# A change to a kernel

A Trainium2 kernel in raw Bass. Each change is traced through the code before it is run; then its result is given, and at the end why.

## The inputs

From the reference program:

~~~python
D_MODEL = 1024
BATCH = 1
SEQ = 256
DEPTH = 2
CHUNK = 64
Q_BLOCK = 128
PLE_DIM = 256
D_FF = 2816
CONV_DIM = 512
CONV_GROUPS = 8
CONV_K = 3
N_HEADS = 8
NOPE_DIM = 128
ROPE_DIM = 64
V_DIM = 128
Q_LORA = 384
KV_LORA = 256
ROPE_THETA = 10000.0
EPS = 1e-6
QK_DIM = NOPE_DIM + ROPE_DIM
ATTN_SCALE = QK_DIM ** -0.5
IN_SPLITS = (CONV_DIM, CONV_DIM, CONV_DIM, Q_LORA, KV_LORA, ROPE_DIM, D_MODEL, D_MODEL)
IN_COLS = sum(IN_SPLITS)
HEAD_DIM = 64
ATTN_WIDTH = D_MODEL // 2
ATTN_HEADS = ATTN_WIDTH // HEAD_DIM
KV_HEADS = 2
GROUP = ATTN_HEADS // KV_HEADS
IDX_HEADS = 16
IDX_DIM = 64
INDEX_TOPK = 256
CONV_WIDTH = D_MODEL // 4
CONV_KERNEL = 31
POOL_WIDTH = D_MODEL // 4
POOL_GROUPS = 4
POOL_GROUP_DIM = POOL_WIDTH // POOL_GROUPS
POOL_WINDOWS = (2, 4, 8, 16)
POOL_PAD = max(POOL_WINDOWS)
MIX_WIDTH = ATTN_WIDTH + CONV_WIDTH + POOL_WIDTH
D_FF_2 = 4 * D_MODEL
ROPE_THETA_2 = 500000.0
ROPE_DIM_2 = HEAD_DIM // 4
MAX_POS_OFFSET = 1024
NORM_EPS = 1e-6
LN_EPS = 1e-5
def setup_inputs(seed=0):
    out = dict(first_inputs(seed))
    for name, value in second_inputs(seed + 1).items():
        if name != "x":
            out[name + "_2"] = value
    return out
def setup_inputs(seed=0):
    import zlib
    import numpy as np
    out = dict(_drawn_inputs(seed))
    spreads = {}
    factors = {'q_norm': 3.255, 'kv_norm': 2.881, 'conv_ln_b_2': 4.396}
    for name, (base, spread) in spreads.items():
        noise = np.random.default_rng([zlib.crc32(name.encode()), seed]).standard_normal(out[name].shape)
        drawn = base * np.exp(spread * noise) if base else spread * noise
        out[name] = __import__('jax').numpy.asarray(drawn.astype(out[name].dtype))
    for name, factor in factors.items():
        out[name] = (out[name] * factor).astype(out[name].dtype)
    return out
~~~

## The kernel

This version passes the check below. Parts that the changes do not touch are left out, as marked.

~~~python
import math
from contextlib import ExitStack
import numpy as np
import concourse.bass as bass
from concourse import mybir
F32 = mybir.dt.float32
F32R = mybir.dt.float32r
I32 = mybir.dt.int32
ALU = mybir.AluOpType
ACT = mybir.ActivationFunctionType
AX_X = mybir.AxisListType.X
P = 128
T = 256
TB = T // P
D = 1024
KD = D // P
# ... lines 17 to 36 left out
HEADS = 8
PAIRS = HEADS // 2
# ... lines 39 to 119 left out
    return (CHUNK_AT[here] + c) % RING
def owner(here, c):
    at = CHUNK_AT[here] + c
    for block, layer in ALL:
        if CHUNK_AT[block, layer] <= at < CHUNK_AT[block, layer] + len(CHUNKS[block]):
            return (block, layer), at - CHUNK_AT[block, layer]
def chunk_shape(here, c):
    (block, _), c = owner(here, c)
    return CHUNKS[block][c]
F1, A1, B1, C1, E1 = 0, 33, 36, 42, 43
D1, GC1, E2 = (E1 + 3, E1 + 4, E1 + 6, E1 + 7), E1 + 5, E1 + 8
W1 = 66
F2 = W1 + 4
P1 = F2 + 32
G1 = F2 + 34
QK2, A2, G2_IN, KV2, P2, Q2, PW2, M2 = 0, 2, 3, 7, 8, 9, 14, 16
QI2 = (None, 4, 5, 6)
WO2_POOL, WO2_LOW, WO2_HIGH, WO2_CONV = 11, 12, 13, 15
INDEX_HEADS = (12, 0, 4, 8)
G2 = M2 + 32
def up_chunk(j):
    return M2 + (2 * j - 3 if j >= 3 else j)
def down_chunk(j):
    return M2 + (2 * j + 4 if j < MLP_STEPS - 3 else MLP_STEPS + j)
U1 = dict(f1=0, a=22, b=25, c=32, e=33, w=84, vec=88, p=89, f2=90, proj=112, gate=116)
UNITS1 = 120
def e_units():
    names = []
    for hp in range(PAIRS):
        names += [(name, hp) for name in ("qn", "qr", "k", "rot", "v")]
        names += [("pt0", hp - 1), ("pt1", hp - 1)] if hp else []
        names += [("gm", hp)]
        names += [("o", hp - 1)] if hp else [("d", 0), ("d", 1)]
        names += [("sc0", hp), ("sc1", hp)] + ([] if hp else [("gc", 1), ("d", 2), ("d", 3)])
    names += [("pt0", PAIRS - 1), ("pt1", PAIRS - 1), ("o", PAIRS - 1), ("gc", 2), ("gc", 3)]
    at = U1["e"] + len(names)
    out = {name: U1["e"] + i for i, name in enumerate(names)}
    out["gc", 0] = U1["c"]
    assert at == U1["w"]
    return out
UE = e_units()
def units_2():
    names = [("qk", 0), ("qk", 1), "a", "g", "kit", ("qit", 0)]
# ... lines 163 to 169 stand in the diff
    names += ["p"] + [("proj", i) for i in range(4)] + [("gate", i) for i in range(4)]
    return {n: i for i, n in enumerate(names)}
U2 = units_2()
UNITS2 = len(U2)
assert UNITS1 % WORK == 0 and UNITS2 % WORK == 0
class Signal:
    def __init__(self, sem, one, two, tokens=0, before=0, between=0):
        self.sem, self.tokens = sem, tokens
        self.names = {1: one if isinstance(one, list) else None, 2: two if isinstance(two, list) else None}
        self.per = {1: len(one) if isinstance(one, list) else one, 2: len(two) if isinstance(two, list) else two}
        self.base = {0: 0, 1: before, 15: before + DEPTH * self.per[1]}
        self.base[2] = self.base[15] + between
        self.base[3] = self.base[2] + DEPTH * self.per[2]
        self.made = {1: 0, 2: 0}
    def after(self, here, event):
        block, layer = here
# ... lines 186 to 189 left out
    def at(self, here, event):
        return self.sem, self.after(here, event)
    def event(self, here, name):
        names = self.names[here[0]]
        at = self.made[here[0]]
# ... lines 195 to 200 left out
        self.per = {1: one, 2: two}
# ... lines 202 to 204 left out
    def at(self, here, unit):
        block, layer = here
        return self.of(unit), (self.base[block] + layer * self.per.get(block, 0) + unit) // WORK + 2
def heads_of(name):
    return [(name, h) for h in range(HEADS)]
def build(nc, ins, out):
    with ExitStack() as ctx:
        def sb(name, shape, dt=F32):
            return ctx.enter_context(nc.sbuf_tensor(name, shape, dt))
        def semaphore(name):
            return ctx.enter_context(nc.semaphore(name))
# ... lines 216 to 232 left out
        ka = sb("ka", [P, 2, 3, T], F32R)
        kb = sb("kb", [P, 2, 3, T], F32R)
# ... lines 235 to 306 left out
        py = cut(fa, 5788, 2, T)
        taps = (cs[:, 0:2, :], cs[:, 2:4, :], av)
        sq_pre = cut(fa, 4156, KD, T)
        idx = fa[:, 6300:6684]
# ... lines 311 to 318 left out
        qih, qil = cut(ra, 2048, 2, 2, T), cut(ra, 3072, 2, 2, T)
        qh, ql = cut(ra, 4096, 4, T), cut(ra, 5120, 4, T)
# ... lines 321 to 328 left out
        acc = ctx.enter_context(nc.psum_tensor("acc", [P, NB, 512], F32))
        work = ctx.enter_context(nc.psum_tensor("work", [P, WORK, 512], F32))
        sums = acc[:, 0, :].rearrange("p (a t) -> p a t", a=2)
# ... lines 332 to 335 left out
        def bank(unit):
            return work[:, unit % WORK, :]
# ... lines 338 to 343 left out
        unit_ready = Signal(semaphore("unit_ready"), UNITS1, UNITS2, before=4)
# ... lines 345 to 349 left out
        dot_ready = Signal(semaphore("dot_ready"), 0, 12)
        relu_done = Signal(semaphore("relu_done"), 0, 12)
        dot_taken = Signal(semaphore("dot_taken"), 0, 12)
# ... lines 353 to 379 left out
        part_2 += [("pt", 0), "pool"] + [("pt", hd) for hd in range(1, 6)] + ["ota", ("pt", 6), ("pt", 7), "otb", "ly", "pw", "p"]
# ... lines 381 to 385 left out
        vec_out = Signal(semaphore("vec_out"),
# ... lines 387 to 392 left out
                         + [x for hd in range(HEADS) for x in [("rinv", hd)] + ([("max", hd + 2)] if hd + 2 < HEADS else [])
# ... lines 394 to 488 left out
        def norm_rows(engine, name, layer, at, n, lead=False, slot=0):
# ... lines 490 to 504 left out
        def _(sp):
            for half in range(2):
                at = slice(half * 512, half * 512 + 512)
                sp.dma_start(x_sb[:, :, at], ins["x"][0, :, at].rearrange("(b p) d -> p b d", p=P)).then_inc(x_full[half], 16)
            def load(block, layer, c):
# ... lines 510 to 513 left out
                if at >= RAWS:
                    sp.wait_ge(lo_done.sem, at - RAWS + 1)
                    sp.sem_inc(slots_free, 1)
                sp.dma_start(dst, src).then_inc(raw_full[at % RAWS], 16)
            def rows_2(layer):
                at = DEPTH + layer
                def rows(*args, **more):
                    norm_rows(sp, *args, **more)
                rows("norm_mix_pre_2", layer, V2_PRE, 8, slot=at)
                rows("norm_mix_post_2", layer, V2_MIXPOST, 8, slot=at)
                rows("norm_mlp_pre_2", layer, V2_MLPPRE, 8, slot=at)
                rows("norm_mlp_post_2", layer, V2_MLPPOST, 8, slot=at)
                rows("conv_dw_2", layer, V2_DW, 62, lead=True, slot=at)
                rows("conv_b_2", layer, V2_CB, 2, slot=at)
                rows("conv_ln_g_2", layer, V2_LG, 2, slot=at)
                rows("conv_ln_b_2", layer, V2_LB, 2, slot=at)
                rows("pool_scale_2", layer, V2_PS, 2, slot=at)
# ... lines 531 to 534 left out
            for layer in range(DEPTH):
                here = (1, layer)
                if layer:
                    sp.wait_ge(*unit_taken.at((1, layer - 1), U1["p"]))
                    sp.sem_inc(slots_free, 1)
# ... lines 540 to 544 left out
                else:
                    sp.wait_ge(vec_ready.sem, 3)
                    sp.sem_inc(slots_free, 1)
# ... lines 548 to 551 left out
            for layer in range(DEPTH):
# ... lines 553 to 555 left out
                sp.sem_inc(slots_free, 1)
# ... lines 557 to 560 left out
                sp.sem_inc(slots_free, 1)
# ... lines 562 to 565 left out
            for i, (tb, at, n) in enumerate(parts):
# ... lines 567 to 576 left out
        def _(gp):
            gp.memset(vrow[:, :, :], 0.0).then_inc(start_rows, 1)
            gp.memset(pw[:, :, :], 0.0)
            gp.memset(ka[:, :, :, :].bitcast(F32), 0.0)
            gp.memset(kb[:, :, :, :].bitcast(F32), 0.0)
            gp.memset(vp[:, :, :, :, :].bitcast(F32), 0.0)
            gp.memset(zero_r[:, :].bitcast(F32), 0.0).then_inc(zeroed, 1)
            for i, name in enumerate(("positions", "positions_2")):
                gp.dma_start(fa[:, 7176 + 256 * i:7432 + 256 * i].bitcast(I32),
                             ins[name].to_broadcast([P, T])).then_inc(start_full, 16)
            for layer in range(DEPTH):
# ... lines 588 to 600 left out
                gp.sem_inc(gp_turn, 1)
# ... lines 602 to 608 left out
                gp.sem_inc(gp_turn, 1)
# ... lines 610 to 613 left out
                for i, (dst, src) in enumerate(sums_of):
                    gp.wait_ge(pool_step.sem, pool_step.after(here, 2 * i))
                    by, rows = 2 ** i, slice(64 * (i % 2), 64 * (i % 2) + 64)
# ... lines 617 to 619 left out
                    gp.tensor_tensor(py[rows, i // 2, :], dst[rows, i // 2, POOL_PAD:], rcnt[rows, i // 2, :],
# ... lines 621 to 626 left out
        def _(act):
# ... lines 628 to 719 left out
            for layer in range(DEPTH):
# ... lines 721 to 754 left out
                act.activation(ka[0:64, 0, 0, :], kr1[0:64, :], ACT.Copy)
                act.activation(kb[64:128, 0, 0, :], kr1[0:64, :], ACT.Copy).then_inc(part_hi.event(here, "kr"), 1)
# ... lines 757 to 764 left out
                def probs_hi(hp):
                    for hd in range(2):
                        u = UE[f"pt{hd}", hp]
                        hi_of_unit(here, u, (f"pt{hd}", hp), pth[:, hd, :], bank(u)[:, 0:384])
                def output_hi(hp):
                    hi_of_unit(here, UE["o", hp], ("o", hp), oh, bank2(UE["o", hp]))
                for hp in range(PAIRS):
# ... lines 772 to 793 left out
                    for hd in range(2):
                        act.wait_ge(vec_out.sem, vec_out.after(here, ("max", 2 * hp + hd)))
                        for tb, (a, n) in enumerate(((0, P), (P, T))):
# ... lines 797 to 866 left out
            for layer in range(DEPTH):
# ... lines 868 to 877 left out
                def relus(c):
                    for i in range(3):
                        act.wait_ge(*dot_ready.at(here, 3 * c + i))
                        act.activation(acc[:, 1 + i, :], acc[:, 1 + i, :], ACT.Relu).then_inc(relu_done.sem, 1)
# ... lines 882 to 899 left out
                def pe_taps():
                    act.wait_ge(*pe_taps_done.at(here, 0))
                    act.wait_ge(*tap_added.at(here, LAST_TAP - 3))
                    act.activation(taps[(LAST_TAP - 1) % 3], acc[:, 3, :].rearrange("p (a t) -> p a t", a=2),
                                   ACT.Copy).then_inc(taps_made.sem, 1)
                def index_queries(c):
                    hi_of_unit(here, U2["qit", c], ("qit", c), qih[:, c % 2, :, :], bank2(U2["qit", c]))
# ... lines 907 to 921 left out
                act.activation(ka[0:64, 0, 2, :], bank(U2["kit"])[0:64, 0:T], ACT.Copy)
                act.activation(kb[64:128, 0, 2, :], bank(U2["kit"])[64:128, 0:T], ACT.Copy).then_inc(part_hi.event(here, "kit"), 1)
# ... lines 924 to 966 left out
                act.activation(ka[0:64, 0, 0:2, :], bank2(U2["kt"])[0:64, :, :], ACT.Copy)
                act.activation(kb[64:128, 0, 0:2, :], bank2(U2["kt"])[64:128, :, :], ACT.Copy).then_inc(part_hi.event(here, "kt"), 1)
                hi_of_unit(here, U2["qt", 0], ("qt", 0), qh[:, 0:2, :], bank2(U2["qt", 0]))
# ... lines 970 to 973 left out
                hi_of_unit(here, U2["qt", 1], ("qt", 1), qh[:, 2:4, :], bank2(U2["qt", 1]))
                def exps(hd):
                    act.wait_ge(*vec_out.at(here, ("max", hd)))
                    for tb, (a, n) in enumerate(((0, P), (P, T))):
# ... lines 978 to 991 left out
                for hd in range(HEADS):
                    if hd + 1 < HEADS:
                        exps(hd + 1)
                    u = U2["pt", hd]
                    hi_of_unit(here, u, ("pt", hd), pt2h[:, hd % 2, :], bank(u)[:, 0:384])
# ... lines 997 to 1023 left out
                output(HEADS - 1)
# ... lines 1025 to 1038 left out
                def squares_of_acc(first):
                    for b in range(NB):
                        act.wait_ge(*acc_done.at(here, first + b))
                        src = acc[:, b, :].rearrange("p (a t) -> p a t", a=2)
# ... lines 1043 to 1092 left out
                if layer == DEPTH - 1:
                    act.wait_ge(last_half, 1)
                    act.activation(gate[:, 3, 0, :], acc[:, 1, 0:T], ACT.Sigmoid).then_inc(last_half, 1)
# ... lines 1096 to 1104 left out
        def _(v):
            made = [0]
            def chain(here, *instructions):
                instructions[-1].then_inc(step, 1)
                made[0] += 1
                v.wait_ge(step, made[0])
# ... lines 1111 to 1147 left out
            def norm_lo(here, n, gain, banks=range(NB), x=None, rows=None):
                hi, lo = x or (xh, xl)
                for k in rows or range(2 * banks[0], 2 * banks[-1] + 2):
# ... lines 1151 to 1156 left out
            def fold(here, event):
                v.wait_ge(*sq_ready.at(here, event + NB - 1))
                chain(here, v.tensor_tensor(sq[:, 0:4, :], sq[:, 0:4, :], sq[:, 4:8, :], ALU.add))
                chain(here, v.tensor_tensor(sq[:, 0:2, :], sq[:, 0:2, :], sq[:, 2:4, :], ALU.add))
# ... lines 1161 to 1168 left out
            def ffn(here, f, u, name, use, following, x=None, third=None):
# ... lines 1170 to 1199 left out
                for b in range(NB):
                    v.wait_ge(acc_done.sem, acc_done.after(here, use * NB + b))
                    v.scalar_tensor_tensor(h[:, 2 * b:2 * b + 2, :], acc[:, b, :].rearrange("p (a t) -> p a t", a=2), 0.5,
# ... lines 1203 to 1211 left out
            def masked_scores(here, unit, slot, s, bias, scale, name, how=ALU.add):
# ... lines 1213 to 1216 left out
                for tb, (a, n) in enumerate(((0, P), (P, T))):
# ... lines 1218 to 1220 left out
            def normalised(here, slot, p, name):
                v.wait_ge(act_out.sem, act_out.after(here, ("exp", name)))
                chain(here, v.reciprocal(small[:, 20 + 2 * slot:22 + 2 * slot], small[:, 16 + 2 * slot:18 + 2 * slot]))
                for tb, (a, n) in enumerate(((0, P), (P, T))):
# ... lines 1225 to 1227 left out
            for i in range(WORK):
                v.sem_inc(unit_taken.of(i), 1)
            v.sem_inc(acc_taken.sem, NB)
            start = (0, 0)
            def rope_angles():
# ... lines 1233 to 1235 left out
                chain(start, v.tensor_copy(turns[:, 0, :], pos[:, 0:T]), v.tensor_copy(turns[:, 1, :], pos[:, T:2 * T]))
                for i in range(2):
                    last = v.tensor_scalar(cs[:, 2 * i, :], turns[:, i, :], consts[:, C_COL + i:C_COL + i + 1], None, ALU.mult)
                chain(start, last)
# ... lines 1240 to 1242 left out
                chain(start, v.tensor_scalar(turns, a0, 1.0 / TWO_PI, magic, ALU.mult, ALU.add))
                chain(start, v.tensor_scalar(turns, turns, magic, None, ALU.subtract))
                for part in TWO_PI_PARTS:
                    chain(start, v.scalar_tensor_tensor(a0, turns, -part, a0, ALU.mult, ALU.add))
                chain(start, v.tensor_scalar(a1, a0, PI_BELOW, -PI_BELOW, ALU.min, ALU.max))
                chain(start, v.tensor_scalar(a0, a0, TWO_PI / 4, None, ALU.add))
                chain(start, v.tensor_scalar(turns, a0, PI_BELOW, TWO_PI, ALU.is_gt, ALU.mult))
                chain(start, v.tensor_tensor(a0, a0, turns, ALU.subtract))
# ... lines 1251 to 1256 left out
            v.tensor_copy(vecs[:, 0, :], acc[:, 1, 0:P]).then_inc(vec_ready.sem, 1)
            cos1, sin1 = (cs[:, i, :] for i in range(2))
            for layer in range(DEPTH):
# ... lines 1260 to 1283 left out
                chain(here, v.memset(z[:, :, 0:2], 0.0))
# ... lines 1285 to 1292 left out
                chain(here, v.tensor_tensor(kr1, kr1, kr2, ALU.add))
# ... lines 1294 to 1307 left out
                v.tensor_tensor(ka[0:64, 1, 0, :], kr1[0:64, :], ka[0:64, 0, 0, :].bitcast(F32), ALU.subtract)
                v.tensor_tensor(kb[64:128, 1, 0, :], kr1[0:64, :], ka[0:64, 0, 0, :].bitcast(F32), ALU.subtract).then_inc(
                    part_lo.event(here, "kr"), 1)
                for i in range(2, 4):
# ... lines 1312 to 1314 left out
                    chain(here, v.tensor_tensor(z[:, t:t + 2, 2:2 + T], z[:, t:t + 2, 2:2 + T], cg[:, t:t + 2, :], ALU.mult))
                    next_lo(here, B1 + i)
                for j in range(3):
# ... lines 1318 to 1323 left out
                    chain(here, last)
# ... lines 1325 to 1332 left out
                def conv_gate(i):
                    v.wait_ge(act_out.sem, act_out.after(here, ("gconv", i)))
                    chain(here, v.tensor_tensor(merged[:, 2 * i:2 * i + 2, :], merged[:, 2 * i:2 * i + 2, :],
# ... lines 1336 to 1346 left out
                def probs_lo(hp):
                    for hd in range(2):
                        u = UE[f"pt{hd}", hp]
                        lo_of_unit(here, u, (f"pt{hd}", hp), ptl[:, hd, :], bank(u)[:, 0:384], pth[:, hd, :])
# ... lines 1351 to 1353 left out
                for hp in range(PAIRS):
# ... lines 1355 to 1389 left out
                    for hd in range(2):
                        masked_scores(here, UE[f"sc{hd}", hp], hd, s_sb, mask1, SCALE1, 2 * hp + hd)
# ... lines 1392 to 1413 left out
                for b in range(NB):
                    v.wait_ge(acc_done.sem, acc_done.after(here, NB + b))
                    v.tensor_tensor(mt[:, b, :, :], acc[:, b, :].rearrange("p (a t) -> p a t", a=2),
# ... lines 1417 to 1453 left out
                if layer == DEPTH - 1:
                    final = vecs[:, 1, V1_FINAL:V1_FINAL + KD]
                    v.memset(joint[:, 24:25], EPS * EPS)
                    chain(here, v.tensor_tensor(joint[:, 0:8], final, vecs[:, 2, V2_PRE:V2_PRE + KD], ALU.mult),
                          v.tensor_tensor(joint[:, 16:24], final, final, ALU.mult))
                    chain(here, v.tensor_scalar(joint[:, 16:24], joint[:, 16:24], EPS, None, ALU.add))
# ... lines 1460 to 1465 left out
                def gate_product(i):
                    v.wait_ge(act_out.sem, act_out.after(here, ("gate", i)))
                    chain(here, v.tensor_tensor(gate[:, i, :, :], gate[:, i, :, :], pp[:, 2 * i:2 * i + 2, :], ALU.mult))
# ... lines 1469 to 1500 left out
            for layer in range(DEPTH):
                here = (2, layer)
                def rope(view, heads, name):
                    n = (P, TB, heads, 16)
                    a, b = (x[:, 0:TB * heads * 16].rearrange("p (a b n) -> p a b n", a=TB, b=heads) for x in (rope_a, rope_b))
                    cos, sin = (rope_cs[:, i, :, :].rearrange("p (a o) n -> p a o n", o=1) for i in range(2))
                    v.tensor_tensor(a, view[:, :, :, 0:16], cos.to_broadcast(n), ALU.mult)
                    v.tensor_tensor(b[:, :, :, 0:8], view[:, :, :, 8:16], sin[:, :, :, 0:8].to_broadcast([P, TB, heads, 8]), ALU.mult)
                    chain(here, v.tensor_tensor(b[:, :, :, 8:16], view[:, :, :, 0:8],
                                                sin[:, :, :, 8:16].to_broadcast([P, TB, heads, 8]), ALU.mult))
                    v.tensor_tensor(view[:, :, :, 0:16], a, b, ALU.add).then_inc(vec_out.event(here, ("rope", name)), 1)
                def rope_unit(unit, name, heads=4):
                    ready(here, U2[unit])
                    rope(bank2(U2[unit])[:, :, 0:heads * 64].rearrange("p a (b n) -> p a b n", b=heads), heads, name)
                def index_queries(c):
                    u = U2["qit", c]
                    lo_of_unit(here, u, ("qit", c), qil[:, c % 2, :, :], bank2(u), qih[:, c % 2, :, :])
                def final_norm(banks):
                    for b in banks:
                        for k in (2 * b, 2 * b + 1):
                            last = v.scalar_tensor_tensor(h[:, k, :], h[:, k, :], column((1, 1), V1_FINAL + k),
                                                          rstd[:, 1, :], ALU.mult, ALU.mult)
                        last.then_inc(h_new.sem, 1)
                def weighted(c):
                    for i in range(3):
# ... lines 1526 to 1532 stand in the diff
                            else:
                                last = v.scalar_tensor_tensor(dst, src, wi[:, tb, hd:hd + 1], dst, ALU.mult, ALU.add)
                            chain(here, last)
                        v.sem_inc(dot_taken.sem, 1)
                def values_lo():
                    v.wait_ge(part_hi.sem, part_hi.after(here, "kd"))
                    for tb in range(TB):
                        last = v.scalar_tensor_tensor(vp[:, 1, tb, :, 64:128],
                                                      bank2(U2["kv"])[:, tb, P:2 * P].rearrange("p (g n) -> p g n", g=2),
                                                      rstd_col[:, tb:tb + 1], vp[:, 0, tb, :, 64:128].bitcast(F32),
                                                      ALU.mult, ALU.subtract)
                    last.then_inc(unit_taken.of(U2["kv"]), 1)
                next_lo(here, QK2)
                v.wait_ge(*col_ready.at(here, 0))
                chain(here, v.reciprocal(rstd_col, std_col))
                for tb in range(TB):
                    ready(here, U2["qk", tb])
                    last = v.tensor_scalar(wi[:, tb, :], bank(U2["qk", tb])[:, 320:336], rstd_col[:, tb:tb + 1], IDX_SCALE,
                                           ALU.mult, ALU.mult)
                chain(here, last)
                rope(work[:, U2["qk", 0] % WORK:U2["qk", 0] % WORK + 2, 0:320].rearrange("p a (b n) -> p a b n", b=5), 5, "qk")
                if layer == 0:
                    v.wait_ge(std_ready.sem, std_ready.after(mid, 0))
                    v.reciprocal(rstd[:, 0, :], std[:, 0, :]).then_inc(rstd_ready.sem, 1)
# ... lines 1557 to 1569 left out
                v.tensor_tensor(ka[0:64, 1, 2, :], kit[0:64, 0:T], ka[0:64, 0, 2, :].bitcast(F32), ALU.subtract)
                v.tensor_tensor(kb[64:128, 1, 2, :], kit[64:128, 0:T], kb[64:128, 0, 2, :].bitcast(F32), ALU.subtract).then_inc(
# ... lines 1572 to 1585 left out
                chain(here, v.tensor_tensor(work_a, idx, causal, ALU.add))
                def keys_lo():
                    v.wait_ge(part_hi.sem, part_hi.after(here, "kt"))
                    kt = bank2(U2["kt"])
                    v.tensor_tensor(ka[0:64, 1, 0:2, :], kt[0:64, :, :], ka[0:64, 0, 0:2, :].bitcast(F32), ALU.subtract)
                    v.tensor_tensor(kb[64:128, 1, 0:2, :], kt[64:128, :, :], kb[64:128, 0, 0:2, :].bitcast(F32), ALU.subtract).then_inc(
                        unit_taken.of(U2["kt"]), 1)
                def queries_lo(i):
                    u = U2["qt", i]
                    lo_of_unit(here, u, ("qt", i), ql[:, 2 * i:2 * i + 2, :], bank2(u), qh[:, 2 * i:2 * i + 2, :])
                src, dst = work_a, work_b
                for r in range(TOPK // 8):
                    spans = [(slice(P * tb, P * tb + P * (tb + 1)), small[:, 64 + 8 * tb:72 + 8 * tb]) for tb in range(TB)]
                    for span, top in spans:
                        last = v.max(top, src[:, span])
                    chain(here, last)
# ... lines 1602 to 1614 left out
                    chain(here, v.memset(small[:, 26:27], 0.0))
                    src, dst = dst, src
                chain(here, v.scalar_tensor_tensor(idx, work_a, PICKED, causal, ALU.subtract, ALU.subtract))
# ... lines 1618 to 1627 left out
                for hd in range(2):
                    masked_scores(here, U2["sc", hd], hd % 2, s2_sb, idx, SCALE2, hd, ALU.subtract)
                queries_lo(1)
                lo_part(here, "pooly", pyl, py, pyh)
                for hd in range(HEADS):
                    rinv(hd)
                    u = U2["pt", hd]
                    if hd + 2 < HEADS:
                        masked_scores(here, U2["sc", hd + 2], hd % 2, s2_sb, idx, SCALE2, hd + 2, ALU.subtract)
                    lo_of_unit(here, u, ("pt", hd), pt2l[:, hd % 2, :], bank(u)[:, 0:384], pt2h[:, hd % 2, :])
# ... lines 1638 to 1655 left out
                    if hd == 6:
# ... lines 1657 to 1660 left out
                        v.sem_inc(unit_taken.of(U2["mean"]), 1)
# ... lines 1662 to 1676 left out
                def copy_of_acc(squares, b):
                    v.wait_ge(*sq_ready.at(here, squares + b))
                    v.tensor_copy(ob[:, 2 * b:2 * b + 2, :], acc[:, b, :].rearrange("p (a t) -> p a t", a=2)).then_inc(
                        acc_taken.sem, 1)
                def fold_of_three(squares):
                    for b in range(1, NB - 1):
                        v.wait_ge(*sq_ready.at(here, squares + b))
                        chain(here, v.tensor_tensor(sq[:, 0:2, :], sq[:, 0:2, :], sq[:, 2 * b:2 * b + 2, :], ALU.add))
                    v.tensor_tensor(sq[:, 0, :], sq[:, 0, :], sq[:, 1, :], ALU.add).then_inc(post_folded.sem, 1)
                def post_norm(name, squares, gain, following, x=None):
# ... lines 1687 to 1702 left out
                    chain(here, scaled_row(0))
                    v.tensor_tensor(h[:, 0, :], h[:, 0, :], ob[:, 0, :], ALU.add).then_inc(first_row.sem, 1)
                    scaled_bank_done(scaled_row(1))
                    norm_lo(here, *following, rows=(0,), x=x)
                    wait_scaled()
                    v.tensor_tensor(h[:, 1, :], h[:, 1, :], ob[:, 1, :], ALU.add).then_inc(h_new.sem, 1)
                    for b in range(1, NB):
# ... lines 1710 to 1715 left out
                        norm_lo(here, *following, rows=(1,) if b == 1 else (2 * b - 2, 2 * b - 1), x=x)
# ... lines 1717 to 1719 left out
                    if name == "mixpost":
                        v.sem_inc(unit_taken.of(U2["mix"]), 1)
# ... lines 1722 to 1766 left out
                def gated_half(a, ready_at):
                    v.wait_ge(*ready_at)
                    chain(here, v.tensor_tensor(gate[:, 3, a, :], gate[:, 3, a, :], pp2[:, 6 + a, :], ALU.mult))
                    return v.tensor_tensor(h[:, 6 + a, :], h[:, 6 + a, :], gate[:, 3, a, :], ALU.add)
                for i in range(2, 4):
# ... lines 1772 to 1777 left out
                    if layer == DEPTH - 1 and i == 2:
                        for tb in range(TB):
                            v.wait_ge(out_ready, tb + 1)
                            v.tensor_copy(out_sb[:, tb, 0:512], acc[:, 2 * tb, :]).then_inc(out_rows, 1)
                        v.wait_ge(out_ready, 3)
                        v.tensor_copy(out_sb[:, :, 512:768], acc[:, 3, :].rearrange("p (a t) -> p a t", a=2)).then_inc(out_rows, 1)
                next_lo(here, G2 + 4)
                if layer < DEPTH - 1:
                    fold((2, 1), 0)
            v.wait_ge(out_ready, 4)
            v.tensor_copy(out_sb[:, 0, 768:1024], acc[:, 1, 0:T]).then_inc(out_rows, 1)
        @block_ctx.tensor
        def _(pe):
            def free(here, unit):
                pe.wait_ge(*unit_taken.at(here, unit - WORK))
            def weights(here, c):
                pe.wait_ge(lo_done.sem, lo_done.after(here, c))
                return w_hi[:, ring(here, c), :], w_lo[:, ring(here, c), :]
            def product(dst, pairs, start=True, stop=True, group=True):
                for i, ((ah, al), (bh, bl)) in enumerate(pairs):
                    pe.matmul(dst, ah, bh, start=start and i == 0, stop=False, skip_group_check=not group)
# ... lines 1799 to 1804 stand in the diff
                    pe.matmul(dst, zero_r[:, :], rot_r[:, :, :].rearrange("p a b -> p (a b)"), start=True, stop=True,
                              skip_group_check=True)
            def tiles(pair, *index):
                return pair[0][index], pair[1][index]
            def columns(w, at, n=P):
                return w[0][:, at:at + n], w[1][:, at:at + n]
            everything = slice(None)
            def project(here, c, unit, depth=KD, cols=256, x=None, first=0, n=2):
                x = x or (xh, xl)
                free(here, unit)
                w = weights(here, c)
                for m in range(n):
                    last = product(bank2(unit)[:, m, :], [(columns(w, k * cols + (first + m) * P), tiles(x, everything, k, everything))
                                                          for k in range(depth)])
                last.then_inc(unit_ready.sem, 1)
            def halves(here, c, unit, between, x=None):
                x = x or (xh, xl)
                free(here, unit)
# ... lines 1823 to 1828 left out
                for m in range(2):
# ... lines 1830 to 1833 left out
                    last = product(bank2(unit)[:, m, :], [(columns(w, k * 256 + m * P), tiles(x, everything, k, everything))
                                                          for k in range(KD)])
                last.then_inc(unit_ready.sem, 1)
            def pair(here, c, units, wait, name=None, norm=None, n=(2, 2), x=None, idle=0):
                x = x or (xh, xl)
                for u in units:
                    free(here, u)
                w = [weights(here, c + i) for i in range(len(units))]
                warm(bank2(units[0])[:, 0, :], idle)
                for k in range(KD):
                    wait(k)
                    for i, u in enumerate(units):
                        for m in range(n[i]):
                            last = product(bank2(u)[:, m, :], [(columns(w[i], k * 256 + m * P), tiles(x, everything, k, everything))],
# ... lines 1848 to 1852 left out
            def pair_by_halves(here, c, units, wait, name, norm):
                w = [None, None]
                def rows_of_unit(i, ks):
                    if w[i] is None:
                        free(here, units[i])
                        w[i] = weights(here, c + i)
                    for k in ks:
                        wait(k)
                        for m in range(2):
                            last = product(bank2(units[i])[:, m, :],
# ... lines 1863 to 1872 left out
                halves(here, c + 2, units[1] + 1, lambda: summed(here, name, norm))
# ... lines 1874 to 1897 left out
            def accumulate(here, c, x, done=None, first=False, banks=range(NB), half=None):
                if half is not None:
                    pe.wait_ge(wide_half, half)
# ... lines 1901 to 1903 left out
                for b in banks:
                    for a in range(2):
                        last = product(acc[:, b, a * T:a * T + T],
# ... lines 1907 to 1914 left out
            def ffn(here, f, u, n, name, use, before_last=None):
                last = f + (33 if before_last is not None else 32)
                e = 0 if use == 0 else FF_STEPS
                if (f, here) == (F1, (1, 0)):
                    free(here, u)
                    for _ in range(16):
                        pe.matmul(bank2(u)[:, 0, 0:P], zero_r[:, :], zero_r[:, :], start=True, stop=True, skip_group_check=True)
                    pe.wait_ge(first_lo, 1)
                    w = w_hi[:, 0, :], w_lo[:, 0, :]
                    for k in range(KD):
# ... lines 1925 to 1927 left out
                        for m in range(2):
                            done = product(bank2(u)[:, m, :], [(columns(w, k * 256 + m * P), tiles((xh, xl), everything, k, everything))],
# ... lines 1930 to 1954 left out
            for b in range(NB):
                pe.wait_ge(x_full[b // 2], 16)
                free(start, b)
# ... lines 1958 to 1962 left out
            flip(acc[:, 1, 0:P], vrow[:, 0, :]).then_inc(vec_ready.sem, 1)
            pe.wait_ge(zeroed, 1)
            for layer in range(DEPTH):
# ... lines 1966 to 1972 left out
                free(here, unit)
# ... lines 1974 to 1984 left out
                def probs(hp):
                    for hd in range(2):
                        u = UE[f"pt{hd}", hp]
                        free(here, u)
# ... lines 1989 to 1992 left out
                def output(hp):
                    u = UE["o", hp]
                    free(here, u)
                    for hd in range(2):
                        pe.wait_ge(*unit_taken.at(here, UE[f"pt{hd}", hp]))
                        values = [(vh[:, hp % 2, kt, hd * P:hd * P + P], vl[:, hp % 2, kt, hd * P:hd * P + P]) for kt in range(TB)]
                        product(bank2(u)[:, hd, :], [(values[0], (pth[:, hd, 0:T], ptl[:, hd, 0:T]))], stop=False)
                        last = product(bank2(u)[:, hd, P:T], [(values[1], (pth[:, hd, T:384], ptl[:, hd, T:384]))], start=False)
# ... lines 2001 to 2004 left out
                for hp in range(PAIRS):
# ... lines 2006 to 2008 left out
                    free(here, u)
                    w = weights(here, c + 1)
                    for hd in range(2):
                        last = product(bank2(u)[:, hd, :],
# ... lines 2013 to 2016 left out
                    free(here, u)
# ... lines 2018 to 2020 left out
                    free(here, u)
                    for tb in range(TB):
                        last = product(
                            bank2(u)[:, tb, :],
                            [(tiles(latent, everything, 3 + k, slice(tb * P, tb * P + P)),
# ... lines 2026 to 2042 left out
                    for hd in range(2):
                        u = UE[f"sc{hd}", hp]
                        free(here, u)
                        kr = (ka, kb)[hd]
                        for tb, at in ((0, 0), (1, P)):
                            n, queries = P * (tb + 1), slice(tb * P, tb * P + P)
                            last = product(bank(u)[:, at:at + n],
                                           [((qnh[:, hd, queries], qnl[:, hd, queries]), (knh[:, hd, 0:n], knl[:, hd, 0:n])),
                                            ((qrh[:, queries], qrl[:, queries]), (kr[:, 0, 0, 0:n], kr[:, 1, 0, 0:n]))])
# ... lines 2052 to 2073 left out
                free(here, U1["vec"])
# ... lines 2075 to 2084 left out
                free(here, U1["p"])
# ... lines 2086 to 2098 left out
            for layer in range(DEPTH):
                here = (2, layer)
                for tb in range(TB):
                    free(here, U2["qk", tb])
                w = [weights(here, QK2)]
                for k in range(KD):
# ... lines 2105 to 2107 left out
                    for tb in range(TB):
                        last = product(bank(U2["qk", tb])[:, 0:336], [(tiles((xh, xl), everything, k, slice(tb * P, tb * P + P)),
# ... lines 2110 to 2113 left out
                halves(here, A2, U2["a"], lambda: summed(here, "pre" if layer else "scale", 0, by_token=True))
                def token_half(c, unit, tb, w):
                    return product(bank2(U2[unit])[:, tb, :], [(tiles((xh, xl), everything, k, slice(tb * P, tb * P + P)),
                                                                columns(w, k * 256, 256)) for k in range(KD)])
                def by_token(c, unit, between=None):
                    free(here, U2[unit])
                    w = weights(here, c)
                    for tb in range(TB):
                        if tb and between is not None:
                            between()
                        last = token_half(c, unit, tb, w)
                    last.then_inc(unit_ready.sem, 1)
                def turned(unit, src, n=2):
                    free(here, U2[unit])
                    for t in range(n):
                        for tb in range(TB):
                            last = flip(bank2(U2[unit])[:, t, tb * P:tb * P + P], src[:, tb, t * P:t * P + P])
# ... lines 2131 to 2147 stand in the diff
                turned(("qit", 0), tm[:, 0, :, :])
                for c in range(1, 4):
                    by_token(QI2[c], ("qi", c))
                    if c == 1:
                        pe.wait_ge(*unit_taken.at(here, U2["kit"]))
                    dots(c - 1)
                    pe.wait_ge(*unit_taken.at(here, U2["qi", c]))
                    turned(("qit", c), tm[:, c % 2, :, :])
                by_token(KV2, "kv")
                dots(3)
                if layer == 0:
                    summed_by_bank(here, 0, sums[:, 0, :], sum_ready.event(here, "pre"), sq_pre)
                project(here, P2, U2["pool"])
                by_token(Q2, ("q", 0))
                pe.wait_ge(*part_hi.at(here, "kd"))
                turned("kt", kd)
                def first_queries():
                    pe.wait_ge(*unit_taken.at(here, U2["q", 0]))
                    turned(("qt", 0), tm[:, 0, :, :])
                by_token(Q2 + 1, ("q", 1), first_queries)
                parts_left = [(j, k) for j in PE_TAPS for k in range(2)]
                def some_parts(n):
                    for j, k in [parts_left.pop(0) for _ in range(n)]:
                        last = pe.matmul(acc[:, 3, k * T:k * T + T], diags[2 * (j - LAST_TAP) + k], yp[:, k, j:j + T],
                                         start=(j, k) == (LAST_TAP, 0), stop=j == CONV_K2 - 1, skip_group_check=True)
                    if not parts_left:
                        last.then_inc(pe_taps_done.sem, 1)
                pe.wait_ge(*dot_taken.at(here, 11))
                pe.wait_ge(*diag_made.at(here, 0))
# ... lines 2177 to 2191 stand in the diff
                    pe.wait_ge(*act_out.at(here, ("exp", hd)))
                    for a in range(3):
                        last = flip(bank(u)[:, a * P:a * P + P], p2_sb[:, hd % 2, a * P:a * P + P])
                    last.then_inc(unit_ready.sem, 1)
                def output(hd):
                    u = U2["out", hd]
                    free(here, u)
                    pe.wait_ge(*unit_taken.at(here, U2["pt", hd]))
                    slot, g = hd % 2, hd // 4
                    values = [(vp[:, 0, kt, g, 64:128], vp[:, 1, kt, g, 64:128]) for kt in range(TB)]
                    product(bank(u)[:, 0:64], [((pt2h[:, slot, 0:P], pt2l[:, slot, 0:P]), values[0])])
                    last = product(bank(u)[:, 64:128], [((pt2h[:, slot, P:T], pt2l[:, slot, P:T]), values[0]),
                                                        ((pt2h[:, slot, T:384], pt2l[:, slot, T:384]), values[1])])
                    last.then_inc(unit_ready.sem, 1)
                def sum_of(unit, src):
                    free(here, U2[unit])
                    for k in range(2):
                        last = pe.matmul(bank(U2[unit])[:, 0:T], ones, src[:, k, :], start=k == 0, stop=k == 1)
                    last.then_inc(unit_ready.sem, 1)
                pe.wait_ge(*unit_taken.at(here, U2["kt"]))
                pe.wait_ge(*unit_taken.at(here, U2["kv"]))
                pe.wait_ge(*unit_taken.at(here, U2["qt", 0]))
                def rows(at):
# ... lines 2215 to 2228 stand in the diff
                    if hd:
                        output(hd - 1)
                    if 1 < hd < 6:
                        if hd == 2:
                            pe.wait_ge(*dot_taken.at(here, 11))
                            for k in range(2):
                                pe.wait_ge(*unit_taken.at(here, U2["poolw", k]))
                        if hd == 5:
                            pe.wait_ge(*taps_made.at(here, len(SENT_TAPS) - 1))
                        accumulate(here, WO2_POOL, rows(6), first=True, banks=(hd - 2,), half=2 * layer + 1 if hd < 4 else None)
                    if hd == 0:
                        pe.wait_ge(*part_lo.at(here, "poolw"))
                        pe.wait_ge(*part_lo.at(here, "pooly"))
                        for k in range(2):
                            u = U2["poolw", k]
                            free(here, u)
                            product(bank(u)[:, 0:T], [((pwh[:, k, :], pwl[:, k, :]), (pyh[:, k, :], pyl[:, k, :]))]).then_inc(
# ... lines 2246 to 2252 left out
                    if hd > 5:
                        pe.wait_ge(*unit_taken.at(here, U2["ota"]))
                        accumulate(here, WO2_LOW, rows(0), banks=(hd - 6,), half=2 * layer + 2)
                pe.wait_ge(*sq_ready.at(here, NB))
                sum_of("var", ln_s)
                output(HEADS - 1)
                accumulate(here, WO2_LOW, rows(0), banks=(2,))
                pe.wait_ge(*unit_taken.at(here, U2["out", HEADS - 1]))
                turned("otb", ot[1])
                accumulate(here, WO2_LOW, rows(0), banks=(3,))
                pe.wait_ge(*unit_taken.at(here, U2["otb"]))
                accumulate(here, WO2_HIGH, rows(2), banks=range(2))
                pe.wait_ge(*part_lo.at(here, "ly"))
                project(here, PW2, U2["pw"], depth=2, x=(lyh, lyl))
                accumulate(here, WO2_HIGH, rows(2), banks=range(2, NB))
                pe.wait_ge(*unit_taken.at(here, U2["pw"]))
                free(here, U2["mix"])
                def sum_by_token(dst, event, norm):
                    pe.wait_ge(*sq_ready.at(here, event + NB - 1))
                    for k in (KD - 2, KD - 1, 0):
                        if k == 0:
                            pe.wait_ge(*post_folded.at(here, norm))
                        for tb in range(TB):
                            last = pe.matmul(dst[:, tb:tb + 1], sq[:, k, tb * P:tb * P + P], ones[:, 0:1],
                                             start=k == KD - 2 and tb == 0, stop=k == 0, skip_group_check=True)
# ... lines 2278 to 2283 left out
                accumulate(here, WO2_CONV, rows(4), done=0)
                free(here, U2["up", 0])
# ... lines 2286 to 2299 left out
                free(here, u)
# ... lines 2301 to 2327 left out
            for tb in range(TB):
                token_rows(acc[:, 2 * tb, :], tb, 0, 4).then_inc(out_ready, 1)
            def third_quarter():
                pe.wait_ge(h_new.sem, h_new.after(end, -2))
                for tb in range(TB):
                    last = token_rows(acc[:, 3, tb * T:tb * T + T], tb, 4, 2)
                last.then_inc(out_ready, 1)
            w = weights(here, G2 + 4)
            rows = [tiles((gh, gl), everything, k, everything) for k in range(KD)]
            product(acc[:, 1, 0:T], [(columns(w, k * 256), rows[k]) for k in range(KD)]).then_inc(last_half, 1)
            third_quarter()
            free(here, U2["gate", 3])
            product(bank(U2["gate", 3])[:, 0:T], [(columns(w, k * 256 + P), rows[k]) for k in range(KD)]).then_inc(
# ... lines 2341 to 2343 left out
            flip(acc[:, 1, 0:P], h[:, 6, 0:P])
            flip(bank(U2["gate", 0])[:, 0:P], h[:, 6, P:T])
            pe.wait_ge(h_new.sem, h_new.after(end, -1))
            flip(acc[:, 1, P:T], h[:, 7, 0:P]).then_inc(out_ready, 1)
            flip(bank(U2["gate", 0])[:, P:T], h[:, 7, P:T]).then_inc(out_ready, 1)
def constants():
    c = np.zeros((P, C_WIDTH), np.float32)
    c[:, C_ID:C_ID + P] = np.eye(P)
    for at, width, half in ((C_R1, 64, 32), (C_R2, 64, 8)):
        for p in range(P):
            if p % width < half:
                c[p + half, at + p] = -1.0
            elif p % width < 2 * half:
                c[p - half, at + p] = 1.0
# ... lines 2358 to 2394 left out
~~~

## The check

Each version is built for the chip and then run in the instruction-level simulator with its race detector on. The run must end, and the outputs must be finite and agree with the reference within bounds. A version can fail by a data race, a semaphore race, a deadlock, NaN or inf, wrong values, a read of memory that it has not written, or a refusal by the build. The simulator fills memory that was never written with NaN and refuses most reads of bytes that still belong to an earlier tile. The race detector takes semaphore waits and drains, with what follows from them, as order. Queue order serves between TensorE's matmuls and transposes, except in the row-tile case below; on another engine it does not order a compute instruction's write after an earlier compute instruction's read, whatever the distance. It also counts as data races, when nothing orders them, two engines on one PSUM bank and 32-partition quadrant, reads included; two matmuls from different row tiles of one tiling mode into one bank and quadrant; and two Pool instructions in which different Q7 cores both read or both write the same 16 partitions, the cores being counted from each operand's start partition. A wait on an engine's compute instruction covers its earlier compute instructions. Most reads of SBUF or PSUM bytes last written under another tensor's name are refused, padding included.

## Change 1, to the kernel above

~~~diff
--- before.py
+++ after.py
@@ -163,7 +163,7 @@
     names += [("qi", 1), ("qit", 1), ("qi", 2), ("qit", 2), ("qi", 3), ("qit", 3), "kv", "pool"]
     names += [("q", 0), "kt", ("qt", 0), ("q", 1), ("sc", 0), ("sc", 1), ("qt", 1)]
     for hd in range(HEADS):
-        names += [("pt", hd)] + ([("sc", hd + 2)] if hd + 2 < HEADS else []) + ([("out", hd - 1)] if hd else [])
+        names += [("pt", hd)] + ([("sc", hd + 2), ("sc", hd + 3)] if hd % 2 == 0 and hd + 2 < HEADS else []) + ([("out", hd - 1)] if hd else [])
         names += {0: [("poolw", 0), ("poolw", 1)], 5: ["ota"], 6: ["mean"]}.get(hd, [])
     names += ["var", ("out", HEADS - 1), "otb", "pw", "mix"]
     names += [("up", j) for j in range(MLP_STEPS)]
@@ -1526,7 +1526,7 @@
                         v.wait_ge(*relu_done.at(here, 3 * c + i))
                         n, dst, tb = (T, idx[:, P:384], 1) if i < 2 else (P, idx[:, 0:P], 0)
                         for g in range(512 // n):
-                            hd = INDEX_HEADS[c] + (2 * i if i < 2 else 0) + g
+                            hd = INDEX_HEADS[c] + (2 * g + i if i < 2 else g)
                             src = acc[:, 1 + i, g * n:g * n + n]
                             if c == 0 and g == 0 and i != 1:
                                 last = v.tensor_scalar(dst, src, wi[:, tb, hd:hd + 1], None, ALU.mult)
@@ -1799,6 +1799,13 @@
                     pe.matmul(dst, ah, bl, start=False, stop=False, skip_group_check=not group)
                     last = pe.matmul(dst, al, bh, start=False, stop=stop and i == len(pairs) - 1,
                                      skip_group_check=not group)
+                return last
+            def side_by_side(dsts, queries, keys):
+                for i, (a, b) in enumerate(((0, 0), (0, 1), (1, 0))):
+                    for half in range(2):
+                        rows = slice(64 * half, 64 * half + 64)
+                        last = pe.matmul(dsts[half], queries[a][rows], keys[half][b][rows], start=i == 0, stop=i == 2,
+                                         tile_position=(64 * half, 0), skip_group_check=True)
                 return last
             def warm(dst, n):
                 for _ in range(n):
@@ -2131,17 +2138,21 @@
                     last.then_inc(unit_ready.sem, 1)
                 def dots(c):
                     pe.wait_ge(*unit_taken.at(here, U2["qit", c]))
-                    for i in range(3):
-                        if c:
-                            pe.wait_ge(*dot_taken.at(here, 3 * (c - 1) + i))
-                        n, queries, heads = (T, slice(P, T), 2) if i < 2 else (P, slice(0, P), 4)
-                        for g in range(heads):
-                            tile = i if i < 2 else g // 2
-                            keys = (ka, kb)[g % 2]
-                            last = product(acc[:, 1 + i, g * n:g * n + n],
-                                           [((qih[:, c % 2, tile, queries], qil[:, c % 2, tile, queries]),
-                                             (keys[:, 0, 2, 0:n], keys[:, 1, 2, 0:n]))])
-                        last.then_inc(dot_ready.sem, 1)
+                    if c:
+                        pe.wait_ge(*dot_taken.at(here, 3 * c - 2))
+                    for tile in range(2):
+                        last = side_by_side([acc[:, 1 + half, tile * T:tile * T + T] for half in range(2)],
+                                            (qih[:, c % 2, tile, P:T], qil[:, c % 2, tile, P:T]),
+                                            [(keys[:, 0, 2, :], keys[:, 1, 2, :]) for keys in (ka, kb)])
+                    last.then_inc(dot_ready.sem, 2)
+                    if c:
+                        pe.wait_ge(*dot_taken.at(here, 3 * c - 1))
+                    for g in range(4):
+                        keys = (ka, kb)[g % 2]
+                        last = product(acc[:, 3, g * P:g * P + P],
+                                       [((qih[:, c % 2, g // 2, 0:P], qil[:, c % 2, g // 2, 0:P]),
+                                         (keys[:, 0, 2, 0:P], keys[:, 1, 2, 0:P]))])
+                    last.then_inc(dot_ready.sem, 1)
                 project(here, G2_IN, U2["g"])
                 pe.wait_ge(*unit_taken.at(here, U2["qk", 1]))
                 turned("kit", kd, 1)
@@ -2177,15 +2188,15 @@
                 pe.wait_ge(*vec_out.at(here, "glu"))
                 some_parts(3)
                 def scores(hd):
-                    u = U2["sc", hd]
-                    free(here, u)
-                    keys = (ka, kb)[hd % 2]
+                    units = [U2["sc", hd + half] for half in range(2)]
+                    for u in units:
+                        free(here, u)
                     for tb, at in ((0, 0), (1, P)):
                         n, queries = P * (tb + 1), slice(tb * P, tb * P + P)
-                        last = product(bank(u)[:, at:at + n],
-                                       [((qh[:, hd // 2, queries], ql[:, hd // 2, queries]),
-                                         (keys[:, 0, hd // 4, 0:n], keys[:, 1, hd // 4, 0:n]))])
-                    last.then_inc(unit_ready.sem, 1)
+                        last = side_by_side([bank(u)[:, at:at + n] for u in units],
+                                            (qh[:, hd // 2, queries], ql[:, hd // 2, queries]),
+                                            [(keys[:, 0, hd // 4, 0:n], keys[:, 1, hd // 4, 0:n]) for keys in (ka, kb)])
+                    last.then_inc(unit_ready.sem, 2)
                 def probs(hd):
                     u = U2["pt", hd]
                     free(here, u)
@@ -2215,14 +2226,13 @@
                     return xh[:, at:at + 2, :], xl[:, at:at + 2, :]
                 some_parts(1)
                 scores(0)
-                scores(1)
                 pe.wait_ge(*unit_taken.at(here, U2["q", 1]))
                 turned(("qt", 1), tm[:, 1, :, :])
                 for hd in range(HEADS):
                     if hd < 2:
                         some_parts(3 - 2 * hd)
                     probs(hd)
-                    if hd + 2 < HEADS:
+                    if hd % 2 == 0 and hd + 2 < HEADS:
                         if hd == 2:
                             pe.wait_ge(*unit_taken.at(here, U2["qt", 1]))
                         scores(hd + 2)
~~~

### Trace

**Step 1. The hunks.**
- Names in `units_2`: the order of `("sc", …)` among `pt`, `out` and `poolw` changes, and with it unit numbers, work banks (unit mod WORK) and `unit_taken` slots.
- `weighted`: the head index `hd` for acc banks 1 and 2.
- New helper `side_by_side`: two 64-row matmul streams with `tile_position=(64*half, 0)`, one destination each.
- `dots`: acc banks 1 and 2 are filled by `side_by_side` with one `dot_ready` increment of 2, and bank 3 by `product` with an increment of 1. The `dot_taken` waits are regrouped.
- `scores`: two `sc` units per call, `unit_ready` raised by 2.
- Call sites: `scores(1)` is gone, and in the loop `scores(hd + 2)` runs for even `hd` only.

**Step 2. Does the name list still match the issue order?** `unit_ready` is one count, so units must be finished in list order. Let s be the number of `("sc", 0)`. The list reads sc0 s, sc1 s+1, qt1 s+2, pt0 s+3, sc2 s+4, sc3 s+5, poolw0 s+6, poolw1 s+7, pt1 s+8, out0 s+9, pt2 s+10, sc4 s+11, sc5 s+12, out1 s+13, pt3 s+14, out2 s+15, pt4 s+16, sc6 s+17, sc7 s+18, out3 s+19, pt5 s+20, out4 s+21, ota s+22, pt6 s+23, out5 s+24, mean s+25.
TensorE issues `scores(0)` then qt1. At hd=0 it issues `probs(0)`, `scores(2)`, then both poolw. At hd=1 it issues pt1 and out0; at hd=2, pt2, sc4 and sc5, out1; at hd=4, pt4, sc6 and sc7, out3. At hd=6 `hd + 2 < HEADS` is false on both sides. The orders agree. There are still six `sc` names in the loop, so UNITS2 and the assert on WORK are unchanged, and from ota onward the numbers are the old ones.

**Step 3. Can `free` now deadlock?** There are eight PSUM banks and acc has NB of them. NB is 4, since banks pair the eight rows of `h`, and WORK is therefore 4. Each unit waits for the unit four before it.
- sc2 and sc3 need sc0 and sc1. VectorE reads both in `for hd in range(2): masked_scores(...)` ahead of its loop.
- poolw0 needs qt1, from `queries_lo(1)`, also ahead of that loop. poolw1 needs pt0, from `lo_of_unit` at hd=0, which depends on sc2, already issued.
- pt1 needs sc2 (VectorE hd=0). out0 needs sc3, read at VectorE hd=1 after `rinv(1)` and before the pt1 read. `rinv(1)` needs only exp 1.
- pt2 and sc4 need poolw0 and poolw1. Their takers are left out. The old numbers made out0 and pt2 need these same two, so they were taken ahead of pt2 already.
- sc5 needs pt1 (VectorE hd=1). out1 needs out0. pt3 needs pt2, whose VectorE read follows `masked_scores` on sc4, issued earlier. out2 needs sc4.
- pt4 needs sc5, read at VectorE hd=3 before the pt3 read. sc6 needs out1, sc7 pt3, out3 out2, pt5 pt4, out4 sc6, ota sc7 (VectorE hd=5).
The taker of `out` is left out; ScalarE's `output(HEADS - 1)` suggests it lies in that loop, one head behind. Every need points to work whose inputs were issued earlier, so no cycle shows.

**Step 4. Does an increment of 2 upset a wait?** `masked_scores` for sc2 waits for a count that is passed when the count jumps to sc3's. The increment sits on the last `half == 1` matmul. Is the `half == 0` stream covered? The Trainium skill's TensorE page states that matmuls start and end in program order, concurrent row tiles included, so one increment on the last is sound. Only TensorE raises `unit_ready` and `dot_ready` in the printed lines. The skill's summary says compute semaphores step by 1, though; no printed compute `then_inc` uses 2, while `v.sem_inc(acc_taken.sem, NB)` steps by more. Whether that note is a limit on the builder cannot be settled here, so a small build risk remains.

**Step 5. Do two row tiles meet in one bank and quadrant?** This is the access the PSUM page warns about.
In `scores`, half 0 goes to `bank(units[0])` and half 1 to `bank(units[1])`, neighbouring units and so different banks. In `dots`, half 0 writes acc bank 1 and half 1 bank 2, for both values of `tile`.
Between calls: sc2 (half 0) lies in bank s mod 4, and sc5 (half 1, s+12) in the same bank. Between them stand `free` on pt1 (s+8) and pt1's own `free` on sc2, which needs VectorE's read after sc2 completed. sc3 (half 1, s+5) and sc6 (half 0, s+17) share a bank through s+9 and s+13 in the same manner. Semaphores order these pairs.
Full-height neighbours are of another tiling mode, and they are separated by `free` or `dot_taken` in any case.

**Step 6. Accumulation flags.** `start=i == 0` clears bits over the whole bank. At tile 1, tile 0's three matmuls into that bank are issued already and in the same row tile. At tb=1 the tb=0 group is closed likewise. The two open groups of one call are in different banks. No partial sum is cut.

**Step 7. Values of the products.** Formerly K was 128, with ka zero in rows 64–127 and kb zero in rows 0–63. ka holds keys in `ka[0:64, …]`, kb in `kb[64:128, …]`, and `rows` picks exactly those halves of keys and queries. The three terms are hi·hi, hi·lo and lo·hi, as in `product`. Shapes are [64,128] stationary by [64,256] or [64,128] moving. The outputs are 256 columns at 0 and 256 in `dots`, and 0:128 and 128:384 in `scores`, all within 512. Operands start at partition 0 or 64, which match the row positions; output starts at partition 0, which matches column 0. The skill does not forbid 64-row tiles for float32r.

**Step 8. Heads in `weighted`.** Bank 1+half, column block `tile`, holds head 2·tile+half. The new index is `2 * g + i`: bank 1 gives 0 and 2, bank 2 gives 1 and 3. Bank 3 has head g, as before. The first write of `idx[:, P:384]` is still c=0, i=0, g=0. Only the order of summation changes, which is rounding.

**Step 9. Waits of `dots`.** For c=1, `3 * c - 2` is event 1, which covers events 0 and 1 in VectorE order, so banks 1 and 2 are both free. `3 * c - 1` is event 2, for bank 3. `relus` waits 3c+1, 3c+2, 3c+3: the first two pass on the jump, and the third waits for bank 3. While ScalarE rewrites banks 1 and 2, `dots` writes only bank 3. For c=0 no wait existed and the banks are the same.

**Step 10. Query data for the second head.** sc3 is now issued with sc2. Both read `hd // 2` = 1, in qt0, waited for before `scores(0)`. `scores(4)` reads tile 2 behind the kept wait on `("qt", 1)`; tile 3 comes from the same unit. Keys follow `hd // 4`, equal for both heads of a pair.

**Step 11. Weighing.** No fault was met. The riskiest new access is the pair of row tiles running together; `dsts[half]` in distinct banks and `free(here, u)` for both units close it. What remains is the builder's view of an increment of 2 and of float32r row tiles. The forecast is that the version passes.

Verdict before the run: it passes the check (chance of passing: 80 in 100).

### Result

The version passed the check. It also gave the right result on a Trainium2 chip.

## Why change 1 passed

A near version failed with a data race:

~~~text
PsumBankConflict: PSUM bank conflict (core 0): PE WRITE(acc) and the earlier PE WRITE(acc) both use PSUM bank 2, partitions 0-31, and nothing orders them: the earlier instruction is PE instruction #10445 and engine PE is only synchronized with PE instructions through #10391. PSUM collision: two Tensor Engine matmuls from different row tiles (stationary operands at SBUF partitions 64 and 0, tiling mode 64x128) write the same PSUM bank quadrant (partitions 0-127 and 0-127) without ordering. The PE array runs different row tiles of one tiling mode concurrently; on trn2 this is NRT error 1004 (PSUM_COLLISION) at 4 or more fp32 columns per matmul and silently wrong sums at 1-2 columns.
[cut]
~~~

From that version to this one (the hunks that bear on the fault; one other is left out):

~~~diff
--- before.py
+++ after.py
@@ -137,6 +137,4 @@
 WO2_POOL, WO2_LOW, WO2_HIGH, WO2_CONV = 11, 12, 13, 15
 INDEX_HEADS = (12, 0, 4, 8)
-DOTS_LATE = ((1, 0), (2, 0), (2, 256), (3, 0))
-DOTS_EARLY = ((1, 256), (3, 256), (1, 384), (3, 384))
 G2 = M2 + 32
 def up_chunk(j):
@@ -2141,11 +2140,18 @@
                     pe.wait_ge(*unit_taken.at(here, U2["qit", c]))
                     if c:
+                        pe.wait_ge(*dot_taken.at(here, 3 * c - 2))
+                    for tile in range(2):
+                        last = side_by_side([acc[:, 1 + half, tile * T:tile * T + T] for half in range(2)],
+                                            (qih[:, c % 2, tile, P:T], qil[:, c % 2, tile, P:T]),
+                                            [(keys[:, 0, 2, :], keys[:, 1, 2, :]) for keys in (ka, kb)])
+                    last.then_inc(dot_ready.sem, 2)
+                    if c:
                         pe.wait_ge(*dot_taken.at(here, 3 * c - 1))
-                    for n, queries, at in ((T, slice(P, T), DOTS_LATE), (P, slice(0, P), DOTS_EARLY)):
-                        for tile in range(2):
-                            last = side_by_side([acc[:, b, x:x + n] for b, x in at[2 * tile:2 * tile + 2]],
-                                                (qih[:, c % 2, tile, queries], qil[:, c % 2, tile, queries]),
-                                                [(keys[:, 0, 2, 0:n], keys[:, 1, 2, 0:n]) for keys in (ka, kb)])
-                    last.then_inc(dot_ready.sem, 3)
+                    for g in range(4):
+                        keys = (ka, kb)[g % 2]
+                        last = product(acc[:, 3, g * P:g * P + P],
+                                       [((qih[:, c % 2, g // 2, 0:P], qil[:, c % 2, g // 2, 0:P]),
+                                         (keys[:, 0, 2, 0:P], keys[:, 1, 2, 0:P]))])
+                    last.then_inc(dot_ready.sem, 1)
                 project(here, G2_IN, U2["g"])
                 pe.wait_ge(*unit_taken.at(here, U2["qk", 1]))
~~~

It holds because no PSUM bank is written by both row tiles without a semaphore wait between them. The weak point is `dots`: `side_by_side` runs the stationary rows 0–63 and 64–127 as two row tiles. The PSUM page and the message both say that different row tiles may not write one bank and quadrant unordered.

The deciding line is `[acc[:, 1 + half, tile * T:tile * T + T] for half in range(2)]`. For both values of `tile`, half 0 writes acc bank 1 and half 1 acc bank 2; `tile` moves only the columns. The early rows go to bank 3 through full-height `product`.

The near version took its destinations from `DOTS_LATE = ((1, 0), (2, 0), (2, 256), (3, 0))`. Slice `at[0:2]` sends half 1 of tile 0 to bank 2; `at[2:4]` sends half 0 of tile 1 to bank 2 as well, with no wait between. The message fits: bank 2, stationary operands at partitions 64 and 0, mode 64x128, and PE instruction #10445 not covered by the synchronisation through #10391. It does not print the loop trip `c`, but in the printed lines this is the only pair of opposite halves on one acc bank with no wait between them. `DOTS_EARLY` is clean in itself: half 0 stays in bank 1 and half 1 in bank 3.

In `scores`, `bank(u)[:, at:at + n] for u in units` gives different banks, and `free` orders later reuse across halves.

The trace in hindsight. The forecast was right. Step 5 decided it: "half 0 writes acc bank 1 and half 1 bank 2, for both values of `tile`" is exactly the property that the near version lacked. 

The result settles step 4's doubt, since an increment of 2 on a matmul builds and runs, and step 7's, since 64-row float32r tiles are accepted and give right values on the chip.

Step 3 rested in part on left-out takers of `out` and `poolw` and on NB and WORK inferred as 4; step 9 took the unprinted body of `after` as event plus one. The pass agrees with all three without showing those lines.

To carry over. When a change splits matmuls into row tiles, list the PSUM bank of every destination by row half over all loop trips, not just within one call. A bank and quadrant that pass from one half to the other in one tiling mode need a wait or an explicit drain between them, because TensorE queue order does not serve there.
